# A change to a kernel

A Trainium2 kernel in raw Bass. Each change is traced through the code before it is run; then its result is given, and at the end why.

## The inputs

From the reference program:

~~~python
D_MODEL = 1024
BATCH = 1
SEQ = 1024
DEPTH = 2
DEC_BATCH = 8
DEC_SEQ = 1
PAST_LEN = 4096
PAGE_SIZE = 128
MIX_W = D_MODEL
MLA_V = 128
MLA_W = D_MODEL // 2
MLA_HEADS = MLA_W // MLA_V
MLA_NOPE = 128
MLA_ROPE = 64
MLA_QK = MLA_NOPE + MLA_ROPE
Q_LORA = (3 * D_MODEL) // 8
KV_LORA = D_MODEL // 4
ROPE_THETA = 10000.0
ATTN_SCALE = MLA_QK ** -0.5
Q_BLOCK = 128
RWKV_W = D_MODEL // 4
RWKV_HEAD = 64
RWKV_HEADS = RWKV_W // RWKV_HEAD
DECAY_LORA = 64
ICLR_LORA = 64
SHIFT_W = 3 * RWKV_W + DECAY_LORA + ICLR_LORA
GN_EPS = 64e-5
GM_W = D_MODEL // 4
GM_GROUPS = 4
GM_GROUP_W = GM_W // GM_GROUPS
CHUNK = 128
IN_SPLITS = (Q_LORA, KV_LORA, MLA_ROPE, MLA_W, SHIFT_W, RWKV_W, GM_W, GM_W, GM_W)
IN_W = Q_LORA + KV_LORA + MLA_ROPE + MLA_W + SHIFT_W + RWKV_W + 3 * GM_W
RMS_EPS = 1e-6
kernel_name = "hybrid_mla_rwkv7_gmlp_step"
F32 = jnp.float32
~~~

The reference program's inputs, by name, type and shape:

~~~text
x_prompt: float32 [1, 1024, 1024]
x_sample: float32 [8, 1, 1024]
c_prompt: float32 [1, 1024]
c_sample: float32 [8, 1024]
cache_ckv: float32 [2, 320, 128, 256]
cache_kpe: float32 [2, 320, 128, 64]
page_table: int32 [8, 32]
state_wkv: float32 [2, 8, 4, 64, 64]
state_shift: float32 [2, 8, 896]
w_ada: float32 [2, 1024, 3072]
b_ada: float32 [2, 3072]
norm_pre_g: float32 [2, 1024]
norm_post_g: float32 [2, 1024]
w_in: float32 [2, 1024, 3136]
q_norm_g: float32 [2, 384]
kv_norm_g: float32 [2, 256]
w_uq: float32 [2, 384, 4, 192]
w_uk: float32 [2, 256, 4, 128]
w_uv: float32 [2, 256, 4, 128]
rw_mu: float32 [2, 896]
rw_w0: float32 [2, 256]
rw_w_decay_up: float32 [2, 64, 256]
rw_a0: float32 [2, 256]
rw_w_a_up: float32 [2, 64, 256]
rw_k_k: float32 [2, 256]
rw_k_a: float32 [2, 256]
rw_r_k: float32 [2, 4, 64]
rw_lnx_g: float32 [2, 256]
rw_lnx_b: float32 [2, 256]
gm_ln_g: float32 [2, 256]
gm_ln_b: float32 [2, 256]
gm_w_s: float32 [2, 4, 128, 128]
gm_b_s: float32 [2, 4, 128]
w_out: float32 [2, 1024, 1024]
~~~

## The kernel

This version passes the check below. Parts that the changes do not touch are left out, as marked.

~~~python
import itertools
from contextlib import ExitStack
import numpy as np
import concourse.bass as bass
from concourse import mybir
F32 = mybir.dt.float32
I32 = mybir.dt.int32
ALU = mybir.AluOpType
ACT = mybir.ActivationFunctionType
AX = mybir.AxisListType
P = 128
D = 1024
KT = D // P
S = 1024
NS = 8
T = S + NS
# ... lines 17 to 37 left out
BLOCKS = ([(f"q{i}", i * 128, 128) for i in range(3)]
# ... lines 39 to 78 left out
def bass_hybrid_trunk(nc, a):
    with ExitStack() as ctx:
# ... lines 81 to 87 left out
        PB = ctx.enter_context(nc.psum_tensor("PB", [P, 8, 512], F32))
        R0 = sb("R0", [P, 8 * T])
        R1 = sb("R1", [P, 4096])
        RB = sb("RB", [P, 25792])
# ... lines 92 to 94 left out
        CST = sb("CST", [P, NCONST])
# ... lines 96 to 114 left out
        ident = CST[:, C_ID:C_ID + P]
# ... lines 116 to 185 left out
        with nc.Fori(0, DEPTH) as layer:
            lay = bass.ds(layer, 1)
            def dram(name):
                ap = a[name][lay]
                names = " ".join("abcdef"[:len(ap.shape) - 2])
                return ap.rearrange(f"o p {names} -> (o p) {names}")
# ... lines 192 to 199 left out
            win_in = [sem(f"win_in{i}") for i in range(4)]
# ... lines 201 to 210 left out
            with nc.Block() as block:
                @block.sync
                def _(sp):
                    sp.dma_start(vec[:], dram("vecs")).then_inc(s_vec, 16)
                    for k in range(NPRE, KT):
                        if k == KT - 1:
                            sp.wait_ge(ada_used, 1)
                        sp.dma_start(ada[k], dram("w_ada")[:, k, :]).then_inc(ada_in[k - NPRE], 16)
                    sp.wait_ge(ada_used, 2)
                    for i in range(4):
                        sp.dma_start(ring[:, i], dram("w_in")[:, i]).then_inc(win_in[i], 16)
# ... lines 222 to 314 left out
                def _(act):
                    act.wait_ge(s_init, 48)
                    act.activation(RB[:, 17472:17472 + D], xt[:, LAST, :], ACT.Square, accum_out=ss[:, LAST:LAST + 1]).then_inc(ss_done, 1)
                    for n in range(16):
                        k, hf = n // 2, n % 2
                        if k % 2 == 0:
                            act.wait_ge(tr_full, n + 1)
                            act.activation(hT[:, k, hf * 512:(hf + 1) * 512], PB[:, 1 + n % 4, :], ACT.Identity).then_inc(tr_act, 1)
                    act.wait_ge(shift_full, 1)
                    act.activation(am[:, 0, :], PB[:, 0, :], ACT.Identity).then_inc(am_done, 1)
# ... lines 325 to 329 left out
                    act.activation(am[0:64, 1, :], PB[0:64, 6, :], ACT.Identity).then_inc(am_done, 1)
# ... lines 331 to 383 left out
            sv_io = sem("sv_io")
            pg_in = [sem(f"pg_in{i}") for i in range(QS)]
            pg_free = sem("pg_free")
# ... lines 387 to 389 left out
            def load(sp, q, freed=0):
                regs = [sp.alloc_register(f"page{q}_{j}") for j in range(8)]
                sp.reg_load(regs, tab[:, 8 * q:8 * q + 8])
                if freed:
                    sp.wait_ge(pg_free, freed)
# ... lines 395 to 441 left out
            X = RB[:, 15464:15464 + 4 * T].rearrange("p (i t) -> p i t", t=T)
# ... lines 443 to 525 left out
            with nc.Block() as block:
                @block.sync
                def _(sp):
                    for i in range(len(BLOCKS)):
# ... lines 530 to 536 left out
                        if i >= 4:
# ... lines 538 to 542 left out
                            sp.dma_start(ring[:, i % 4], dram("w_in")[:, i]).then_inc(win_in[i % 4], 16)
                        if i == 1:
                            sp.dma_start(wkv_in, dram("w_kv").rearrange("p (k c) -> p k c", k=KT)).then_inc(s_wkv, 16)
                        if i == 2:
                            sp.dma_start(wuq, dram("w_uq")).then_inc(s_wuq, 16)
                            sp.dma_start(wuk, dram("w_uk")).then_inc(s_w, 16)
                            sp.dma_start(wuv, dram("w_uv")).then_inc(s_w, 16)
                            sp.dma_start(wukT, dram("w_ukT")).then_inc(s_w, 16)
                            sp.dma_start(wsT[:], dram("gm_ws")).then_inc(s_w, 16)
                            sp.dma_start(rup[:], dram("rw_up")).then_inc(s_w, 16)
                            sp.dma_start(shs[:], dram("state_shift")).then_inc(s_w, 16)
# ... lines 554 to 563 left out
                        if i == blkno["rw6"] + 4:
                            for j in (lastjob("rw6") - 1, lastjob("rw6")):
                                sp.wait_ge(pj_free[j % 2], j // 2 + 1)
                            sp.dma_start(dram("shift"), pT[:, :, S:T + 1]).then_inc(s_sh, 16)
                    sp.wait_ge(s_x0, 32)
                    sp.wait_ge(vn_done, 1)
                    sp.dma_start(dram("vchunk_p"), vraw[:, 7, :]).then_inc(s_out, 16)
                    sp.dma_start(dram("vchunk_s"), vraw[0:NS, 8, :]).then_inc(s_out, 16)
# ... lines 572 to 577 left out
                    sp.dma_start(a["scr"][0:4].rearrange("v b c -> b v c"), svlo.rearrange("b (v c) -> b v c", v=4)).then_inc(sv_io, 16)
                    sp.dma_start(a["scr"][4:6].rearrange("v b c -> b v c"), svhi.rearrange("b (v c) -> b v c", v=2)).then_inc(sv_io, 16)
# ... lines 580 to 584 left out
                def _(pe):
# ... lines 586 to 591 left out
                    def project(n):
                        i = blkno[n]
                        free_big(n)
                        pe.wait_ge(win_in[i % 4], 16 * (i // 4 + 1))
                        for k in range(KT):
                            for c in range(3):
                                mm = pe.matmul(bigbank(n)[:, c, :], ring[:, i % 4, k, :], hT[:, k, c * CH:(c + 1) * CH],
                                               start=(k == 0), stop=(k == KT - 1))
                        mm.then_inc(big_full, 1)
# ... lines 601 to 620 left out
                    for k in range(3):
                        mm = pe.matmul(smlbank("ssq", 0)[:, 256:256 + NS], ones, mixT[:, k, S:T], start=(k == 0), stop=(k == 2),
                                       skip_group_check=True)
# ... lines 624 to 663 left out
                    for t in range(9):
# ... lines 665 to 669 left out
                        pe.transpose(smlbank("kt", t)[:, 2 * P:2 * P + rows(t)], kpeo[0:rows(t), t, :],
                                     ident[0:rows(t), 0:rows(t)]).then_inc(sm_full, 1)
# ... lines 672 to 715 left out
                    def project(j, hf):
                        n, c = JOBS[j]
                        if hf == 0:
                            if j < 2:
                                pe.wait_ge(sm_free, len(sml) - 1 + j)
                            else:
                                pe.wait_ge(pj_free[j % 2], j // 2)
                            if c == 0 and n != "gvs":
                                for i in ([blkno["gv0"], blkno["gv1"]] if n == "gv" else [blkno[n]]):
                                    pe.wait_ge(win_in[i % 4], 16 * (i // 4 + 1))
                        for k in range(4 * hf, 4 * hf + 4):
                            if n == "gv":
                                w2 = ring[:, bass.ds(0, 2, step=3), k, :]
                                if c < NT:
                                    mm = pe.matmul(jobbank(j)[:, 0:256].rearrange("p (w c) -> p w c", w=2), hT[:, k, cols(c)], w2,
                                                   start=(k == 0), stop=(k == KT - 1))
                                else:
                                    g = 32 * (k % 4)
                                    mm = pe.matmul(jobbank(j)[g:g + 32, 0:256].rearrange("p (w c) -> p w c", w=2), hT[:, k, last32], w2,
                                                   start=(k < 4), stop=(k >= 4), skip_group_check=True)
                            elif n == "gvs":
                                if k == 4:
                                    pe.wait_ge(gv8_done, 1)
                                    mm = pe.matmul(jobbank(j)[0:NS, 0:256], pick8, gv8, start=True, stop=True)
                            else:
                                mm = pe.matmul(jobbank(j)[:, 0:CH], ring[:, blkno[n] % 4, k, :], hT[:, k, chunk(c)],
                                               start=(k == 0), stop=(k == KT - 1))
                        if hf == 1:
                            mm.then_inc(pj_full, 1)
                        elif j == len(JOBS) - 1:
                            mm.then_inc(hl_done, 1)
# ... lines 747 to 778 left out
                    def outputs(u):
# ... lines 780 to 784 left out
                        pe.matmul(PB[:, 5, P:2 * P], vv[:, i + 1, h * P:(h + 1) * P], probT[u % 2][:, i + 1, 1, :],
                                  start=False, stop=True, skip_group_check=True).then_inc(pv_full, 1)
# ... lines 787 to 851 left out
                def _(act):
# ... lines 853 to 865 left out
                    for h in range(H):
                        full(f"qn{h}")
                        act.activation(qT[:, h, :].rearrange("p (c t) -> p c t", c=3), bigbank(f"qn{h}"), ACT.Identity).then_inc(big_free, 1)
                    for h in range(H):
                        full(f"k{h}")
                        b = 3 * (bigno[f"k{h}"] % 2)
                        act.activation(kT[:, h, :].rearrange("p (c t) -> p c t", c=2), PB[:, b:b + 2, :], ACT.Identity).then_inc(big_free, 1)
                    def leave(j):
                        n, c = JOBS[j]
                        if n[:2] == "gv":
                            return
                        act.wait_ge(pj_full, j + 1)
                        if (n, c) == ("rw0", 0):
                            act.wait_ge(s_out, 64)
                        f = int(n[-1])
                        if n[:2] == "rw":
                            to, fn = pT[:, f, 1 + c * CH:1 + (c + 1) * CH], ACT.Identity
                        elif n[:2] == "gu":
                            to, fn = uT[:, f, chunk(c)], ACT.Identity
                        elif n[:2] == "gg":
                            to, fn = mixT[:, 6 + f, chunk(c)], ACT.Identity
                        elif n[:2] == "rg":
                            to, fn = mixT[:, 4 + f, chunk(c)], ACT.Silu
                        else:
                            to, fn = mixT[:, f, chunk(c)], ACT.Silu
                        act.activation(to, jobbank(j)[:, 0:CH], fn).then_inc(pj_free[j % 2], 1)
# ... lines 892 to 902 left out
                    def turned(n):
# ... lines 904 to 906 left out
                        for j in range(0, i + 1, 4):
                            act.wait_ge(pt_full, ptc(n) + j // 4 + 1)
                            w = min(4, i + 1 - j)
                            act.activation(probT[u % 2][:, j:j + w, n % 2, :], PB[:, tbank(n, j), 0:w * P].rearrange("p (j c) -> p j c", c=P),
                                           ACT.Identity).then_inc(pt_done, 1)
# ... lines 912 to 922 left out
                    def chunk_factors(f, part):
                        if part == 1:
                            act.activation(X[:, f, 0:S], X[:, f, 0:S], ACT.Exp, scale=-KAPPA).then_inc(ea_done, 1)
                            return
                        act.wait_ge(cm_done, f + 1)
                        act.activation(X[:, 2 + f, 0:S], X[:, f, 0:S], ACT.Exp, scale=KAPPA).then_inc(ea_done, 1)
# ... lines 929 to 932 left out
                    for what, n, x in plan:
# ... lines 934 to 952 left out
                        elif what == "sv":
                            act.wait_ge(sv_full, 1)
                            act.activation(svlo.rearrange("p (j c) -> p j c", c=512), PB[0:NS, 0:2, :], ACT.Identity)
                            act.activation(svhi, PB[0:NS, 2, :], ACT.Identity).then_inc(sv_done, 1)
# ... lines 957 to 1007 left out
                def _(dve):
# ... lines 1009 to 1097 left out
                    def leave(j):
                        n, t = JOBS[j]
                        if n[:2] != "gv":
                            return
                        dve.wait_ge(pj_full, j + 1)
                        if (n, t) == ("gv", NT):
                            dve.tensor_copy(gv8, jobbank(j)[:, 0:256]).then_inc(pj_free[j % 2], 1)
                            dve.drain().then_inc(gv8_done, 1)
                            return
                        if n == "gvs":
                            t = NT
                        dve.tensor_copy(vraw[0:rows(t), t, :], jobbank(j)[0:rows(t), 0:256]).then_inc(pj_free[j % 2], 1)
                        dve.drain()
                        dve.bn_stats(bst[:, t, :], vraw[:, t, :])
                        dve.drain()
                        dve.bn_aggr(mv[:, t, :], bst[:, t, :])
                        if t == 8:
                            dve.drain()
                            dve.tensor_scalar(vve, mv[:, :, 1], 1.0, 1e-5, ALU.mult, ALU.add).then_inc(pw_ask, 1)
# ... lines 1117 to 1253 left out
            kt_used = sem("kt_used")
            nm_done = sem("nm_done")
            xe_done = sem("xe_done")
# ... lines 1257 to 1272 left out
            ty_done = sem("ty_done")
# ... lines 1274 to 1287 left out
            so_done = sem("so_done")
            po_done = sem("po_done")
            s_uv = sem("s_uv")
            s_or = sem("s_or")
            s_wo = ada_in
            s_gate = sem("s_gate")
            gr_full = sem("gr_full")
            gr_done = sem("gr_done")
            blk = lambda x, r, c: x.rearrange("p (d r c) -> p d r c", d=4, r=r, c=c)
            AK = [blk(R1[:, o:o + 512], 2, HC) for o in (0, 512)]
# ... lines 1298 to 1305 left out
            PT = RB[:, 16856:17368].rearrange("p (s m) -> p s m", s=4)
# ... lines 1307 to 1313 left out
            gp = sm2[:, 80:152].rearrange("p (k c) -> p k c", c=9)
            wuv2 = R4[:, 2066:3090].rearrange("p (r c) -> p r c", r=2)
            orow = R4[0:NS, t6 + 368:t6 + 624]
            grows = R4[:, t6 + 624:t6 + 880]
            gate_rows = a["scr"].rearrange("v b c -> (v b) c")[NS:NS + 36].rearrange("(r g) c -> r g c", g=4)
            wo = RB[:, 0:8 * D].rearrange("p (k c) -> p k c", c=D)
# ... lines 1320 to 1324 left out
            mx16, L16, mxm = (sm2[:, o:o + 16] for o in (0, 16, 32))
            Lo2, mxo, fw, gl2, w2 = (sm2[:, o:o + 2] for o in (48, 50, 52, 54, 56))
            m1, nM, gl, rw, nmb = (sm2[:, o:o + 1] for o in (58, 59, 60, 61, 62))
# ... lines 1328 to 1332 left out
            NH = 2 * NS
            NB = 10
            fcol = lambda rb: RP + 32 * rb if rb < 8 else 32 * (rb - 8)
            chain = ("Z", "U", "H", "G", "O")
            PE_PAIR = (
                "S00 S01 Z0 MA U0 PT- S02 H0 S03 S04 PV- X1 S05 Y1 S06 S07 Z1 S08 S09 U1 X2 S10 H1 Y2 S11 PT0 S12 OO "
                "X3 PV0 Y3 S13 S14 S15 X4 AK TA Y4 S16 S17 TB S18 X5 S19 Y5"
            ).split()
            DVE_PAIR = (
                "T02 T03 T04 MA T05 T06 H0 LV T07 T08 T09 Y1 T10 MX0 T11 G0 T12 D H1 Y2 T13 T14 T15 G1 T16 Y3 T17 T18 "
                "T19 AK Y4 T20 T21 MX1"
            ).split()
            ACT_PAIR = (
                "Z0 U0 PT- MA X1 Z1 U1 X2 EX0 PT0 OO X3 X4 TA X5 TB Y5 EX1"
            ).split()
            def pair_plan(words):
                out = []
                for p in range(NS):
                    for w in words:
                        if w[0] in "ST" and w[1] in "012":
                            out.append((2 * p + int(w[1]), w[0], int(w[2])))
                        elif w[:2] in ("PT", "PV", "MX", "EX"):
                            h = 2 * p - 1 if w[2] == "-" else 2 * p + int(w[2])
                            out.extend((h, w[:2], s) for s in range(4 if w[:2] == "PV" else 1))
                        else:
                            out.append((p, "rw", w))
                return [x for x in out if 0 <= x[0] < NH]
            rec = lambda *names: [(NS, "rw", n) for n in names]
            fc = lambda g: (0, "FC", g)
# ... lines 1362 to 1371 stand in the diff
                def _(sp):
                    load(sp, 3)
                    sp.dma_start(gsum, a["gsum"]).then_inc(s_gs, 16)
                    sp.wait_ge(sv_io, 32)
                    for q in range(4):
                        sp.dma_start(svk[bass.ds(q, 32, step=4)], a["scr"][0:5].rearrange("v b (h k) -> (b h) v k", k=64)).then_inc(sv_io, 16)
                    sp.dma_start(svv, a["scr"][5].rearrange("b (m c) -> (b m) c", c=16)).then_inc(sv_io, 16)
# ... lines 1379 to 1384 stand in the diff
                    sp.wait_ge(so_done, 1)
# ... lines 1386 to 1407 stand in the diff
                def _(pe):
                    qp = [slice(32 * q, 32 * q + 32) for q in range(4)]
                    heads = [(d, d // 2, d % 2, w) for d in range(4) for w in range(2)]
                    def prepare(p, n):
# ... lines 1412 to 1416 left out
                        if n == "MA":
                            if p >= 1:
                                pe.wait_ge(ty_done, p)
                            for d, c, f, w in heads:
                                mm = pe.matmul(B[hp[w], :, d, :], A2[hp[w], f, at(c)], A13[hp[w], bass.ds(0, 2, step=2), f, at(c)],
                                               start=True, stop=True, skip_group_check=True)
                            mm.then_inc(ma_full, 1)
                        elif n == "AK":
                            if p >= 1:
                                pe.wait_ge(oo_done, p)
                            for d, c, f, w in heads:
                                mm = pe.matmul(B6[hp[w], d], pT[hp[w], 2 + f, at1(c)], A13[hp[w], bass.ds(0, 2, step=2), f, at(c)],
                                               start=True, stop=True, skip_group_check=True)
                            mm.then_inc(ak_full, 1)
                        elif n == "TA":
                            pe.wait_ge(pp_done, 2 * p + 1)
                            for f in range(2):
                                pe.transpose(PB[:, 4, f * P:(f + 1) * P], A2[:, f, p * P:(p + 1) * P], ident)
                            for f in range(2):
                                mm = pe.transpose(PB[:, 4, (2 + f) * P:(3 + f) * P], pT[:, 2 + f, p * P + 1:(p + 1) * P + 1], ident)
# ... lines 1437 to 1478 left out
                    def follow(p, n):
# ... lines 1480 to 1497 left out
                        elif n[0] == "U":
                            pe.wait_ge(ty_done, p + 1)
# ... lines 1500 to 1513 left out
                        elif n == "OO":
                            pe.wait_ge(st_done, 2 * p + 3)
                            for c, f in ((0, 0), (0, 1), (1, 0), (1, 1)):
# ... lines 1517 to 1521 left out
                                for w in range(2):
                                    mm = pe.matmul(BO[hp[w], f, c, :], S0[hp[w], i % 4, f, :], A3[hp[w], f, i * HC:(i + 1) * HC],
                                                   start=False, stop=True, skip_group_check=True)
                            mm.then_inc(oo_full, 1)
                    for h, what, g in PE_PLAN:
                        if what == "rw" and g[0] in chain:
                            if h >= 1:
                                follow(h - 1, g)
                        elif what == "rw":
                            prepare(h, g)
                        elif what == "S":
                            if h == 0 and g == 0:
                                pe.wait_ge(sv_done, 1)
                            if g == 0 and h >= 2:
                                pe.wait_ge(xe_done, h - 1)
                            pe.wait_ge(kt_done, NB * h + g + 1)
                            k = KTr[:, (NB * h + g) % 4].rearrange("p (s c) t -> p c s t", c=2)
                            for c in range(2):
                                for q in (0, 2, 1, 3):
                                    o = 2 * (q // 2) + c
                                    mm = pe.matmul(PB[qp[o], 2 * (h % 2) + q % 2, 0:256], Q4[qp[q], g, :], k[qp[q], c], start=(g == 0), stop=(g == NB - 1),
                                                   skip_group_check=True, tile_position=(32 * q, 32 * o))
                            mm.then_inc(kt_used, 1)
                        elif what == "PT":
                            pe.wait_ge(xe_done, h + 1)
# ... lines 1547 to 1550 left out
                            for s in range(4):
                                mm = pe.transpose(PB[:, 4, s * P:(s + 1) * P], prb[:, s * P:(s + 1) * P], ident)
                            mm.then_inc(pp_full, 1)
                        elif what == "PV":
# ... lines 1555 to 1560 stand in the diff
                            if s % 2 == 1:
                                mm.then_inc(pg_free, 1)
                            if h == NH - 1 and s == 3:
# ... lines 1564 to 1577 stand in the diff
                            if g == 1:
                                pe.wait_ge(cb_done, 1)
                                pe.transpose(PB[0:1, 4, 0:P], m1, ident).then_inc(cb_full, 1)
                            elif g == 2:
                                pe.wait_ge(cb_done, 2)
                                pe.matmul(PB[:, 4, 256:257], g128, ones[0:1, 0:1], start=True, stop=True, skip_group_check=True).then_inc(cb_full, 1)
                            elif g == 4:
                                pe.wait_ge(s_gs, 16)
                                pe.wait_ge(cb_done, 4)
                                pe.matmul(PB[:, 4, 258:259], gsum, gl, start=True, stop=True, skip_group_check=True).then_inc(cb_full, 1)
                            elif g == 6:
                                pe.wait_ge(os_ready, 1)
                                for r in range(2):
                                    mm = pe.matmul(PB[:, 4, r * 32:(r + 1) * 32], osb[:, r * P:(r + 1) * P], gsum[:, 0:32], start=True, stop=True, skip_group_check=True)
                                mm.then_inc(os_full, 1)
                @block.scalar
                def _(act):
                    def prepare(p, n):
# ... lines 1596 to 1598 left out
                        if n == "MA":
                            act.wait_ge(ma_full, p + 1)
                            act.wait_ge(ab_done, p + 1)
                            for w in range(2):
                                op = act.activation(Lo[64 * w:64 * w + 32], B[64 * w:64 * w + 32, 0, :, 32:64], ACT.Identity, scale=-1.0)
# ... lines 1604 to 1618 left out
                        elif n == "Y5":
                            act.wait_ge(y_full, LEVELS * p + LEVELS)
                            act.activation(Tt[k][:, :, 32:64], B32, ACT.Identity)
                            act.activation(Tt[k][:, :, 0:32], Tc, ACT.Identity, scale=e0c).then_inc(ty_done, 1)
                        elif n[0] == "X":
                            act.wait_ge(x_full, LEVELS * p + int(n[1]))
                            act.activation(XX, B32, ACT.Identity).then_inc(x_done, 1)
                    def follow(p, n):
                        if n[0] == "Z":
                            i = 2 * p + int(n[1])
                            act.wait_ge(z_full, i + 1)
                            act.activation(Zs, PB[:, 6, 0:P].rearrange("p (f v) -> p f v", f=2), ACT.Identity).then_inc(z_done, 1)
                        elif n[0] == "U":
                            c = int(n[1])
                            act.wait_ge(uu_full, 2 * p + c + 1)
                            act.activation(nU[:, c], PB[:, 6, 0:P].rearrange("p (f v) -> p f v", f=2), ACT.Identity, scale=-1.0).then_inc(uu_done, 1)
                        elif n == "OO":
                            act.wait_ge(oo_full, p + 1)
                            act.activation(A3[:, :, p * P:(p + 1) * P], PB[:, 6, 0:2 * P].rearrange("p (f t) -> p f t", f=2), ACT.Identity).then_inc(oo_done, 1)
                    for h, what, g in ACT_PLAN:
                        if what == "rw" and g[0] in chain:
                            if h >= 1:
                                follow(h - 1, g)
                        elif what == "rw":
                            prepare(h, g)
                        elif what == "EX":
# ... lines 1645 to 1647 left out
                            act.activation(prb.rearrange("p (s q c) -> p q s c", s=8, q=2), sc_(h).rearrange("p q (s c) -> p q s c", s=8),
                                           ACT.Exp, bias=nmb, scale=SCALE, accum_out=L16[:, h:h + 1]).then_inc(xe_done, 1)
                        elif what == "PT":
                            act.wait_ge(pp_full, h + 1)
                            if h:
                                act.wait_ge(pg_free, 2 * h)
                            t4 = PB[:, 4, :].rearrange("p (s w m) -> p s w m", s=4, w=2)
                            for w in range(2):
                                for e in range(2):
# ... lines 1657 to 1664 stand in the diff
                            act.activation(fw, mxo, ACT.Exp, bias=nM, scale=SCALE)
                            act.activation(eo, kn, ACT.Exp, bias=nM[0:32], scale=SCALE).then_inc(cb_exp, 1)
                @block.gpsimd
                def _(pool):
# ... lines 1669 to 1680 left out
                    pool.wait_ge(sv_io, 16 * 8)
# ... lines 1682 to 1693 left out
                def _(dve):
                    def turn(n):
                        h, rb = n // NB, n % NB
                        if n >= 4:
                            dve.wait_ge(kt_used, n - 3)
# ... lines 1699 to 1755 left out
                    for h, what, g in DVE_PLAN:
                        if what == "rw" and g[0] in chain:
                            if h >= 1:
                                follow(h - 1, g)
                        elif what == "rw":
                            prepare(h, g)
                        elif what == "T":
                            turn(NB * h + g)
                        elif what == "MX":
                            dve.wait_ge(kt_used, NB * (h + 1))
                            dve.tensor_reduce(mxa, sc_(h), AX.XY, ALU.max)
                            dve.drain()
                            dve.tensor_copy(mxb[0:64], mxa[64:128])
                            dve.tensor_copy(mxb[64:128], mxa[0:64])
                            dve.drain()
                            dve.tensor_tensor(mx16[:, h:h + 1], mxa, mxb, ALU.max)
# ... lines 1772 to 1781 stand in the diff
                            dve.tensor_tensor(m1, mxo[:, 0:1], mxo[:, 1:2], ALU.max)
                            dve.drain()
                            dve.tensor_tensor(m1[0:32], m1[0:32], kn, ALU.max).then_inc(cb_done, 1)
                        elif what == "FC" and g == 2:
                            dve.wait_ge(cb_full, 1)
                            dve.tensor_reduce(gm1, PB[0:1, 4, 0:P].rearrange("p (c m) -> p m c", c=4), AX.X, ALU.max)
                            dve.drain()
                            dve.tensor_copy(g128.rearrange("p (c m) -> p c m", c=4), gm1.unsqueeze(1).broadcast_to([1, 4, 32])).then_inc(cb_done, 1)
                        elif what == "FC" and g == 3:
# ... lines 1791 to 1796 stand in the diff
                            dve.tensor_reduce(gl, gl2, AX.X, ALU.add)
                            dve.drain()
                            dve.tensor_tensor(gl[0:32], gl[0:32], eo, ALU.add).then_inc(cb_done, 1)
                        elif what == "FC" and g == 5:
                            dve.wait_ge(cb_full, 3)
                            dve.reciprocal(rw, PB[:, 4, 258:259])
                            dve.drain()
                            dve.tensor_scalar(w2, fw, rw, None, ALU.mult)
                            dve.tensor_tensor(we, eo, rw[0:32], ALU.mult)
# ... lines 1806 to 1846 left out
            cols = lambda t: slice(t * P, t * P + rows(t))
            following = lambda k: a["w_ada"][bass.ds(1 - layer, 1), :, k, :].rearrange("o p c -> (o p) c")
# ... lines 1849 to 1854 stand in the diff
                    sp.dma_start(xt[:, 0:NT, :], a["x_stream"][lay, 0:S].rearrange("l (t p) d -> p (l t) d", p=P)).then_inc(s_x, 16)
                    sp.dma_start(xt[0:NS, NT, :], a["x_stream"][lay, S:T].rearrange("l p d -> (l p) d")).then_inc(s_x, 16)
# ... lines 1857 to 1866 left out
                def _(pe):
# ... lines 1868 to 1874 left out
                    def var(u):
                        if u >= 2:
                            pe.wait_ge(ve_done, u - 1)
                        pe.wait_ge(cs_done, u + 1)
                        pe.matmul(PB[:, 6 + u % 2, 0:CH], half, csq[:, u % 2, :], start=True, stop=True).then_inc(vr_full, 1)
                    def project(t, ks):
                        n = rows(t)
                        if t == 1 and ks[0] == 0:
                            pe.wait_ge(om_done, 1)
                        if t >= 2 and ks[0] == 0:
                            pe.wait_ge(ot_done, t - 1)
                        if 4 in ks:
# ... lines 1887 to 1893 stand in the diff
                        if 5 in ks:
# ... lines 1895 to 1901 stand in the diff
                    mean(3)
                    pe.wait_ge(s_or, 16)
                    for f in range(2):
                        pe.transpose(PB[:, 3, f * NS:(f + 1) * NS], orow[:, f * P:(f + 1) * P], ident[0:NS, 0:NS])
                    pe.wait_ge(s_uv, 16)
                    for h in range(H):
# ... lines 1908 to 1923 stand in the diff
                        else:
                            pe.wait_ge(mn_done, 6)
                            pe.wait_ge(gn_done, 6)
                            for k in range(KT):
                                for c in range(4):
                                    mm = pe.matmul(PB[32 * c:32 * c + NS, 4, 0:256], mixT[:, k, S:T], wo[:, k, c * 256:(c + 1) * 256],
                                                   start=(k == 0), stop=(k == KT - 1), skip_group_check=True)
                            mm.then_inc(o_full, 1)
                @block.scalar
                def _(act):
# ... lines 1934 to 1939 left out
                    def root(u):
                        act.wait_ge(ve_done, u + 1)
                        act.activation(sdv[:, u % 2, :], sdv[:, u % 2, :], ACT.Sqrt).then_inc(sd_done, 1)
                    def sums(t):
                        n = rows(t)
                        act.wait_ge(o_full, pos[t] + 1)
                        if t == NT:
                            for c in range(4):
                                act.activation(o8[:, c * 256:(c + 1) * 256], PB[32 * c:32 * c + NS, 4, 0:256], ACT.Identity)
# ... lines 1949 to 1953 left out
                    for u in (0, 1):
                        root(u)
                    for u in (2, 3):
                        square(u)
                    for u in (2, 3):
# ... lines 1959 to 1972 stand in the diff
                        n = rows(t)
                        if pos[t]:
# ... lines 1975 to 1980 left out
                def _(dve):
# ... lines 1982 to 1986 left out
                    def variance(u):
                        dve.wait_ge(vr_full, u + 1)
                        dve.tensor_scalar(sdv[:, u % 2, :], PB[:, 6 + u % 2, 0:CH], 1.0 / 64, 64e-5, ALU.mult, ALU.add).then_inc(ve_done, 1)
                    def finish(u):
                        f, c = GU[u]
                        cc = slice(c * CH, (c + 1) * CH)
                        x, sd = A3[:, f, cc], sdv[:, u % 2, :]
                        dve.wait_ge(sd_done, u + 1)
                        dve.reciprocal(sd, sd)
                        dve.drain()
                        dve.tensor_tensor(x, x, sd, ALU.mult)
                        dve.drain()
                        dve.tensor_scalar(x, x, vec[:, V_LG + f:V_LG + f + 1], vec[:, V_LB + f:V_LB + f + 1], ALU.mult, ALU.add)
                        dve.drain()
                        dve.tensor_tensor(x, x, q_(f)[:, cc], ALU.add)
                        dve.drain()
                        dve.tensor_tensor(mixT[:, 4 + f, cc], mixT[:, 4 + f, cc], x, ALU.mult).then_inc(gn_done, 1)
                    def leave(t):
                        n = rows(t)
                        dve.wait_ge(os_done, pos[t] + 1)
                        dve.tensor_scalar(oms[0:n, t:t + 1], oss[0:n, t:t + 1], 1.0 / D, 1e-6, ALU.mult, ALU.add).then_inc(om_ready, 1)
                        dve.wait_ge(or_ready, pos[t] + 1)
                        g = gg if t < NT else gs
                        if t == 0:
                            dve.wait_ge(s_gate, 32)
                        dve.scalar_tensor_tensor(otmp[0:n, pos[t] % 2, :], o8 if t == NT else pair(t)[0:n, :], ors[0:n, t:t + 1], g, ALU.mult, ALU.mult).then_inc(ot_done, 1)
                        dve.drain()
                        if t == 0:
                            dve.wait_ge(s_x, 32)
                        dve.tensor_tensor(xt[0:n, t, :], otmp[0:n, pos[t] % 2, :], xt[0:n, t, :], ALU.add).then_inc(y_done, 1)
                    centre(0)
                    centre(1)
                    variance(0)
                    variance(1)
                    centre(2)
                    centre(3)
                    finish(0)
# ... lines 2024 to 2027 left out
                    finish(1)
                    variance(2)
# ... lines 2030 to 2048 stand in the diff
            nc.gpsimd.sem_clear(range(min(nums), max(nums) + 1))
            nc.all_engine_barrier()
# ... lines 2051 to 2054 left out
def layout(i):
# ... lines 2056 to 2064 left out
    return {
# ... lines 2066 to 2074 left out
        "w_in": np.stack([win[..., c:c + w] for _, c, w in BLOCKS], axis=2),
# ... lines 2076 to 2091 left out
def kernel(**inputs):
# ... lines 2093 to 2101 left out
    aps["scr"] = nc.dram_tensor("scr", (6, NS, 256), F32).ap()
# ... lines 2103 to 2105 left out
~~~

## The check

Each version is built for the chip and then run in the instruction-level simulator with its race detector on. The run must end, and the outputs must be finite and agree with the reference within bounds. A version can fail by a data race, a semaphore race, a deadlock, NaN or inf, wrong values, a read of memory that it has not written, or a refusal by the build. The simulator fills memory that was never written with NaN and refuses most reads of bytes that still belong to an earlier tile.

## Change 1, to the kernel above

~~~diff
--- before.py
+++ after.py
@@ -1362,10 +1362,12 @@
             wp = lambda k: (0, "WP", k)
             pv = lambda s: (NH - 1, "PV", s)
             PE_PLAN = pair_plan(PE_PAIR)
-            PE_PLAN = PE_PLAN[:-1] + rec("Z0") + PE_PLAN[-1:] + [wp(0)] + rec("U0") + [(NH - 1, "PT", 0)] + rec("H0") + [fc(1), wp(1)] + \
-                rec("Z1") + [fc(2), pv(0)] + rec("U1") + [pv(1)] + rec("H1") + [pv(2), pv(3), fc(4)] + rec("OO") + [wp(2), fc(6), (0, "GT", 0)]
+            PE_PLAN = PE_PLAN[:4] + [(0, "GT", 0)] + PE_PLAN[4:-1] + rec("Z0") + PE_PLAN[-1:] + [wp(0)] + rec("U0") + [(NH - 1, "PT", 0), fc(1)] + \
+                rec("H0") + [fc(2)] + rec("Z1") + [pv(0), pv(1)] + rec("U1") + [fc(4), pv(2), pv(3)] + rec("H1") + [wp(1)] + rec("OO") + [fc(6), wp(2)]
             ACT_PLAN = pair_plan(ACT_PAIR)
-            ACT_PLAN = ACT_PLAN[:-2] + rec("Z0") + ACT_PLAN[-2:] + rec("U0") + [(NH - 1, "PT", 0)] + rec("Z1") + [fc(3)] + rec("U1", "OO") + [(0, "GT", 0)]
+            i = ACT_PLAN.index((0, "rw", "X2"))
+            ACT_PLAN = ACT_PLAN[:i] + [(0, "GT", 0)] + ACT_PLAN[i:-2] + rec("Z0") + ACT_PLAN[-2:] + rec("U0") + [(NH - 1, "PT", 0)] + rec("Z1") + \
+                [fc(3)] + rec("U1", "OO") + [(0, "RT", 0)]
             DVE_PLAN = pair_plan(DVE_PAIR) + [fc(1)] + rec("H0", "G0") + [fc(2), fc(3), fc(4)] + rec("H1") + [fc(5), fc(6)]
             with nc.Block() as block:
                 @block.sync
@@ -1379,6 +1381,11 @@
                     sp.dma_start(ssv.rearrange("p v k -> p (v k)"), dram("state_wkv")).then_inc(sv_io, 16)
                     for q in range(4, 2 * NH):
                         load(sp, q, max(q - QS + 1, 0))
+                        if q == 8:
+                            sp.wait_ge(sv_io, 16 * 8)
+                            sp.wait_ge(gr_done, 1)
+                            for g in range(4):
+                                sp.dma_start(gate_rows[:, g], grows[32 * g:32 * g + 9]).then_inc(sv_io, 16)
                         if q == 5:
                             for b in range(NS):
                                 sp.dma_start(knB[4 * b:4 * b + 4], a["ckv"][lay, S + b:S + b + 1].rearrange("l p c -> (l p) c").broadcast_to([4, KVL])).then_inc(s_kn, 16)
@@ -1386,22 +1393,19 @@
                     sp.dma_start(dram("wkv_s"), ssv.rearrange("p v k -> p (v k)")).then_inc(sv_io, 16)
                     sp.wait_ge(so_done, 2)
                     sp.dma_start(a["scr"][0].rearrange("b (m c) -> (b m) c", c=16), svo).then_inc(sv_io, 16)
-                    sp.wait_ge(sv_io, 16 * 10)
+                    sp.wait_ge(sv_io, 16 * 14)
                     sp.dma_start(orow, a["scr"][0]).then_inc(s_or, 16)
                     sp.wait_ge(pg_free, 28)
-                    for i in (0, 1):
-                        sp.dma_start(wo[:, 2 * i:2 * i + 2], dram("w_out")[:, 2 * i:2 * i + 2]).then_inc(s_wo[i], 16)
-                    sp.wait_ge(pg_free, 30)
-                    for i in (3, 2):
-                        sp.dma_start(wo[:, 2 * i:2 * i + 2], dram("w_out")[:, 2 * i:2 * i + 2]).then_inc(s_wo[i], 16)
+                    sp.dma_start(wo[:, 0], dram("w_out")[:, 0]).then_inc(s_wo[0], 16)
+                    sp.wait_ge(kt_used, NB * (NH - 1))
+                    sp.dma_start(wo[:, 1], dram("w_out")[:, 1]).then_inc(s_wo[0], 16)
                     sp.wait_ge(ta_done, NS)
                     sp.wait_ge(ak_done, NS)
                     sp.dma_start(wuv2, dram("w_uv")).then_inc(s_uv, 16)
+                    sp.wait_ge(kt_used, NB * NH)
+                    sp.dma_start(wo[:, 2], dram("w_out")[:, 2]).then_inc(s_wo[1], 16)
                     sp.wait_ge(st_done, NCH + 1)
                     sp.dma_start(dram("wkv_p"), S0[:, NCH % 4]).then_inc(sv_io, 16)
-                    sp.wait_ge(gr_done, 1)
-                    for g in range(4):
-                        sp.dma_start(gate_rows[:, g], grows[32 * g:32 * g + 9]).then_inc(sv_io, 16)
                     sp.wait_ge(sv_io, 16 * 15)
                     sp.wait_ge(s_or, 16)
                 @block.tensor
@@ -1555,6 +1559,8 @@
                             pe.wait_ge(pp_done, h + 1)
                             f = h % 2
                             s, q = g, 2 * h + g // 2
+                            if h == 0 and s == 0:
+                                pe.wait_ge(gr_done, 1)
                             for c in range(4):
                                 mm = pe.matmul(PB[qp[c], 7, f * KVL:(f + 1) * KVL], PT[:, s, 32 * c:32 * c + 32], qpage(q)[:, (4 * s + c) % 8, RP:RP + KVL],
                                                start=(h == 0 and s == 0), stop=(h >= NH - 2 and s == 3), skip_group_check=True)
@@ -1564,14 +1570,13 @@
                                 pe.drain().then_inc(ol_full, 1)
                         elif what == "WP":
                             pe.wait_ge(xe_done, NH - 1)
-                            pe.wait_ge(s_wo[g // 2], 32)
+                            pe.wait_ge(s_wo[g // 2], 32 + 16 * (g % 2))
                             for hf in range(2):
                                 pe.matmul(PB[:, hf, :], mixT[:, g, 0:P], wo[:, g, hf * 512:(hf + 1) * 512], start=(g == 0), stop=False)
                         elif what == "GT":
                             pe.wait_ge(st_done, 1)
-                            pe.wait_ge(ty_done, NS)
                             for k in range(KT):
-                                mm = pe.matmul(PB[32 * (k // 2):32 * (k // 2) + 9, 5, (k % 2) * P:(k % 2 + 1) * P], gp[:, k, :], ident, start=True, stop=True, skip_group_check=True)
+                                mm = pe.matmul(PB[32 * (k // 2):32 * (k // 2) + 9, 7, (k % 2) * P:(k % 2 + 1) * P], gp[:, k, :], ident, start=True, stop=True, skip_group_check=True)
                             mm.then_inc(gr_full, 1)
                         elif what == "FC":
                             pe.wait_ge(pp_done, NH)
@@ -1657,8 +1662,10 @@
                                     op = act.activation(PT[hp[w], :, e * 64:(e + 1) * 64], t4[hp[e], :, w, :], ACT.Identity)
                             op.then_inc(pp_done, 1)
                         elif what == "GT":
+                            act.wait_ge(sv_io, 32)
                             act.wait_ge(gr_full, 1)
-                            act.activation(grows, PB[:, 5, 0:256], ACT.Identity).then_inc(gr_done, 1)
+                            act.activation(grows, PB[:, 7, 0:256], ACT.Identity).then_inc(gr_done, 1)
+                        elif what == "RT":
                             act.activation(sm2[:, 152:153], ones[:, 0:1], ACT.Sqrt)
                         elif what == "FC" and g == 3:
                             act.wait_ge(cb_done, 3)
@@ -1772,10 +1779,8 @@
                             dve.drain()
                             dve.tensor_scalar(nmb, mx16[:, h:h + 1], -SCALE, n8[:, h // 2:h // 2 + 1], ALU.mult, ALU.add).then_inc(nm_done, 1)
                         elif what == "FC" and g == 1:
-                            dve.wait_ge(xe_done, NH)
                             dve.tensor_tensor(mxm.rearrange("p (b f) -> p b f", f=2), mx16.rearrange("p (b f) -> p b f", f=2),
                                               m8.unsqueeze(2).broadcast_to([P, NS, 2]), ALU.mult)
-                            dve.tensor_reduce(Lo2, L16.rearrange("p (b f) -> p f b", f=2), AX.X, ALU.add)
                             dve.drain()
                             dve.tensor_reduce(mxo, mxm.rearrange("p (b f) -> p f b", f=2), AX.X, ALU.add)
                             dve.drain()
@@ -1791,6 +1796,9 @@
                             dve.wait_ge(cb_full, 2)
                             dve.tensor_scalar(nM, PB[:, 4, 256:257], -SCALE, None, ALU.mult).then_inc(cb_done, 1)
                         elif what == "FC" and g == 4:
+                            dve.wait_ge(xe_done, NH)
+                            dve.tensor_reduce(Lo2, L16.rearrange("p (b f) -> p f b", f=2), AX.X, ALU.add)
+                            dve.drain()
                             dve.wait_ge(cb_exp, 1)
                             dve.tensor_tensor(gl2, Lo2, fw, ALU.mult)
                             dve.drain()
@@ -1849,6 +1857,9 @@
             with nc.Block() as block:
                 @block.sync
                 def _(sp):
+                    sp.dma_start(wo[:, 3], dram("w_out")[:, 3]).then_inc(s_wo[1], 16)
+                    for i in (3, 2):
+                        sp.dma_start(wo[:, 2 * i:2 * i + 2], dram("w_out")[:, 2 * i:2 * i + 2]).then_inc(s_wo[i], 16)
                     rows9 = a["scr"].rearrange("v b c -> (v b c)").rearrange("(r c) -> r c", c=D)[2:11]
                     sp.dma_start(gg, rows9[0:1].broadcast_to([P, D])).then_inc(s_gate, 16)
                     sp.dma_start(gs, rows9[1:9]).then_inc(s_gate, 16)
@@ -1887,7 +1898,7 @@
                             pe.wait_ge(gn_done, 2 * ((min((t + 1) * P, T) - 1) // CH) + 2)
                         for k in ks:
                             if t == 0:
-                                pe.wait_ge(s_wo[k // 2], 32)
+                                pe.wait_ge(s_wo[k // 2], 48 if k == 3 else 32)
                             for hf in range(2):
                                 mm = pe.matmul(PB[0:n, 2 * (t % 2) + hf, :], mixT[:, k, cols(t)], wo[:, k, hf * 512:(hf + 1) * 512],
                                                start=(k == 0), stop=(k == 5))
@@ -1895,7 +1906,6 @@
                             mm.then_inc(o_full, 1)
                     mean(0)
                     mean(1)
-                    project(0, [3])
                     var(0)
                     var(1)
                     mean(2)
@@ -1908,16 +1918,18 @@
                         for r in range(2):
                             mm = pe.matmul(PB[:, 2, h * NS:(h + 1) * NS], wuv2[:, r, h * P:(h + 1) * P], olat[:, r, h, :], start=(r == 0), stop=(r == 1))
                     mm.then_inc(om_full, 1)
+                    project(0, [3])
+                    var(2)
+                    var(3)
                     project(0, [6, 7])
-                    var(2)
                     project(1, [0, 1, 2, 3])
                     project(0, [4, 5])
-                    var(3)
                     mean(4)
                     mean(5)
-                    project(1, [6, 7, 4, 5])
+                    project(1, [6, 7])
                     var(4)
                     var(5)
+                    project(1, [4, 5])
                     for t in ORD[2:]:
                         if t < NT:
                             project(t, [0, 1, 2, 3, 6, 7, 4, 5])
@@ -1959,14 +1971,15 @@
                         root(u)
                     for u in (4, 5):
                         square(u)
-                    for u in (4, 5):
-                        root(u)
                     for i, t in enumerate(ORD):
                         if i:
                             e = ORD[i - 1]
                             act.wait_ge(y_done, i)
                             act.activation(sqx[0:rows(e), :], xt[0:rows(e), e, :], ACT.Square, accum_out=ss[0:rows(e), e:e + 1]).then_inc(ss_done, 1)
                         sums(t)
+                        if i == 1:
+                            for u in (4, 5):
+                                root(u)
                 @block.gpsimd
                 def _(pool):
                     for t in ORD:
@@ -2030,19 +2043,20 @@
                     variance(3)
                     centre(4)
                     centre(5)
+                    leave(0)
                     finish(2)
                     finish(3)
-                    variance(4)
-                    variance(5)
-                    leave(0)
-                    finish(4)
-                    finish(5)
                     for i in range(1, 9):
                         e = ORD[i - 1]
                         m = rows(e)
                         dve.wait_ge(ss_done, 1 + i)
                         dve.tensor_scalar(ms[0:m, e:e + 1], ss[0:m, e:e + 1], 1.0 / D, 1e-6, ALU.mult, ALU.add).then_inc(ms_ready, 1)
                         leave(ORD[i])
+                        if i == 1:
+                            variance(4)
+                            variance(5)
+                            finish(4)
+                            finish(5)
             nums = [s.num for s in sems]
             assert sorted(nums) == list(range(min(nums), max(nums) + 1))
             nc.gpsimd.dma_reset(range(min(nums), max(nums) + 1))
~~~

### Trace

1. The diff in order:
 - Plans: PE `GT` moves to index 4. ACT `GT` moves before p=0's `X2`, with a new `RT` at the tail. The tail records `fc`, `pv` and `wp` are reordered.
 - Sync: the four gate DMAs move to q == 8. The `sv_io` wait becomes 16*14. `wo` is loaded in slices 0, 1, 2, with two DMAs on `s_wo[0]`.
 - PE: `PV` gains a `gr_done` wait, `WP` waits 32 or 48, and `GT` writes bank 7 instead of 5 without the `ty_done` wait.
 - ACT: `GT` gains `sv_io` 32, and the Sqrt becomes `RT`.
 - DVE: the `xe_done` wait and the `Lo2` reduce move from FC 1 to FC 4.
 - Last block: `wo` slices 3, 6:8 and 4:6 load there. PE projections, ACT roots and DVE `leave(0)` are reordered.

2. Does `sv_io` still count correctly? The two `scr` stores give 32, four `svk` loads plus `svv` give 112, and the `state_wkv` load gives 128. The sync engine waits for 128 before the gate DMAs, which reach 192. `wkv_s` makes 208 and `scr[0]` makes 224 = 16*14. `wkv_p` makes 240 = 16*15. The pool's wait for 16*8 is met only by the first eight, since later increments follow the sync engine's own 128 wait. ACT's wait for 32 is covered in the same way by `sp.wait_ge(sv_io, 32)`.

3. Can the early gate stores damage `scr`? `gate_rows` covers flat rows 8..43, inside v = 1..5, which `svk` and `svv` read. Those loads are inside the 128 that is awaited. `scr[0]`, rows 0..7, is disjoint. The last block reads rows9[2:11], 2048 to 11263 in elements, the same rows, after the 16*14 wait and the block end. This closes.

4. Is bank 7 free for `GT`? PE_PLAN[:4] at p=0 is S00, S01, Z0, MA, because PT- has h = -1 and is filtered. `GT` then writes quadrants 0..3, columns 0..255, of bank 7. The first `PV` (h=0, s=0) follows and now waits `gr_done` 1. Its start flag clears the bits of the whole bank in each quadrant. At h=1 the f=1 half finds clear bits and overwrites, as the Trainium skill's PSUM page states. ACT also copies rows 9..31 of each quadrant, which `GT` does not write. The bank's earlier contents come from lines left out, and only nine rows per quadrant are stored.

5. Can the early `GT` deadlock? PE needs `st_done` 1, whose increment is in left-out lines. ACT `GT` needs `gr_full` 1 and `sv_io` 32. PE issues `GT` before the later X work that ACT reaches afterwards. The sync engine at q == 8 needs `gr_done` and 128, neither of which needs page 9. No cycle shows. The writer of `gp` and the other users of the `grows` bytes are left out too.

6. Do the reordered FC records still meet? DVE runs FC 1, H0, G0, FC 2, 3, 4, H1, FC 5, 6. PE runs PT, FC 1, H0, FC 2, Z1, PV 0 and 1, U1, FC 4, PV 2 and 3, H1, WP 1, OO, FC 6. PE FC 1 needs `cb_done` 1, which DVE gives before its H0. PE FC 2 needs `cb_done` 2 after DVE FC 2, which needs only `cb_full` 1. ACT FC 3 follows Z1 and gives `cb_exp` for DVE FC 4. PE FC 4 then meets `cb_done` 4. FC 1 uses `mx16`, written by DVE. `L16`, from ACT, is now read only after `xe_done` NH, with a drain after the reduce. No cycle and no unordered read appear.

7. What does `s_wo` count? `s_wo = ada_in`, and each used entry already holds 16 from the `ada` load in this layer, so 32 meant one more DMA. Now `sp.dma_start(wo[:, 0], ...).then_inc(s_wo[0], 16)` is followed by `sp.wait_ge(kt_used, NB * (NH - 1))` and `sp.dma_start(wo[:, 1], ...).then_inc(s_wo[0], 16)`. The values are 16, 32, 48. PE's `WP` waits 32 for g=0 and 48 for g=1.

8. Can the second DMA's increments meet the wait for 32? The gate between them is `kt_used` 150, from PE's S matmuls through h=14. It does not wait for the first DMA to land. `wp(0)` is placed after the last pair's Y5, hence after all S steps, where `kt_used` is 160. So nothing makes the second DMA wait until PE has passed 32. The sync engine may issue the second while the first is still moving.

9. Does the queue order close it? Both come from the sync engine. The Trainium skill's DMA page says completion is not FIFO per issuing engine, and warns that two in-flight DMAs sharing one semaphore let early completions of the later fill the count. With 16 held, nine increments of slice 0 and seven of slice 1 make 32 while part of `wo[:, 0]` has not landed. PE would then read `wo[:, 0]` without an ordering. This suspicion does not close.

10. Is `s_wo[1]` alike? `wo[:, 2]` gives 32, and `WP` 2 waits 32 inside the block. `wo[:, 3]` is issued in the next block, after PE has passed, and `project(0, [3])` waits 48. That one is ordered. `s_wo[2]` and `s_wo[3]` carry one DMA each to 32.

11. Does the last block hang? `leave(0)` needs `o_full` 1, from `project(0, [4, 5])`, whose `gn_done` need is 2*(127 // 344) + 2 = 2, met by finish 0 and 1. ACT has then done roots 2 and 3 and squares 4 and 5. Square 4 needs mean 4, which PE issues after project 0 without needing `leave(0)`. For t=1 the `gn_done` need is again 2. At i=1 ACT does `sums` and then root 4, which needs `ve_done` 5. DVE gives that after `leave(ORD[1])`, which needs only `sums`. `sdv[:, 0]` is rewritten by `variance(4)` after `finish(2)`. No cycle. Whether `sqx` shares bytes with `sdv` is in left-out lines.

12. Weighing: most moves carry their waits along. The open fault is the wait for 32 on `s_wo[0]`, which increments of two unordered DMAs can meet. A detector should report this as a semaphore race, with the data race on `wo[:, 0]` as its consequence. The forecast is a failure by semaphore race.

Verdict before the run: it fails with a semaphore race (chance of passing: 17 in 100).

### Result

The version failed with a semaphore race.

~~~text
SemaphoreRace: PE (I-9488) waits for semaphore $109 ada_in4 >= 32, which can be met by SP (I-5523) (incremented it to 32) and also by SP (I-5529) (incremented it to 48): on hardware the wait may pass after either.
~~~

## Trying a fix

Steps 8 and 9 found it: PE's wait is `WP` 0 on `ada_in4`, `s_wo[0]`; SP's I-5523 is slice 0 reaching 32, I-5529 slice 1 reaching 48. The repair must land slice 0 before slice 1 is issued, keeping the split and both counts.

~~~diff
--- before.py
+++ after.py
@@ -1399,4 +1399,5 @@
                     sp.dma_start(wo[:, 0], dram("w_out")[:, 0]).then_inc(s_wo[0], 16)
                     sp.wait_ge(kt_used, NB * (NH - 1))
+                    sp.wait_ge(s_wo[0], 32)
                     sp.dma_start(wo[:, 1], dram("w_out")[:, 1]).then_inc(s_wo[0], 16)
                     sp.wait_ge(ta_done, NS)
~~~

The sync engine now issues slice 1 only after slice 0 has brought 32, so the increments to 48 come after those that PE's wait counted. The new wait needs only a DMA already issued, so it adds no cycle, and no count changes. `s_wo[1]` has its second load in the next block. The remaining risk is a hidden race in left-out lines, such as early `grows` bytes or `sqx` against `sdv`; passing is more likely than not. Chance of passing: 69 in 100.

The patched version passed the check.

The run confirms that the race on `s_wo[0]` is gone with both counts kept; the patched version was not run on a chip. The patch cures the fault, because slice 0 must land before slice 1 is issued. It gives up their overlap, and holds SP's later loads, `wuv2` among them, behind slice 0. The try's "must" is too strong: holding slice 1 until PE has passed its wait for 32 would also order the increments. That `ada_in4` is `s_wo[0]` fits the counts, though the naming line is left out. No other printed place needs mending.

## Why change 1 failed

The rule comes from the message and from the Trainium skill's DMA page: a wait names a landed DMA only if the increments of the next DMA on that semaphore are ordered after the wait, or after the increments that the wait counts. The gate on `kt_used` gave no such order, since PE reaches its count before `wp(0)`.

A chip would be exposed too: PE could multiply with stale `wo[:, 0]` (not run). In the kernel before the change, each `s_wo[i]` carried one `wo` DMA, to 32.

The trace in hindsight. The forecast was right. Steps 7 to 9 decided it, and their numbers recount.

Step 11 is false in "`leave(ORD[1])`, which needs only `sums`": `leave` also has `dve.wait_ge(or_ready, pos[t] + 1)`, whose increment is not printed. Step 4 gives a false reason with "because PT- has h = -1 and is filtered": S00, S01, Z0 and MA are the first four words of `PE_PAIR`, and `PT-` stands after `U0`, so the filter plays no part; the four names are right. Neither slip touches the cause.

Steps 4, 5 and 11 rested partly on left-out lines: bank 7's earlier contents, the `st_done` increment, the writer of `gp` and users of `grows`, and whether `sqx` shares bytes with `sdv`. The patched version keeps the early `GT` and the reordered last block and passes, which settles those doubts for the simulator only. No second fault was named. The patched version leaves `s_wo[1]` with two DMAs, one in each block, and passes, which agrees with step 10.

To carry over. When a change splits one DMA into several on the same semaphore, check for each intermediate wait value that the next DMA cannot be issued until the waiter has passed or the earlier DMA has landed; a gate on some other engine progress that is reached before that wait does not order them.
